# A change to a kernel

A Trainium2 kernel in Tile. Each change is traced through the code before it is run; then its result is given, and at the end why.

## The inputs

From the reference program:

~~~python
D_MODEL = 1024
BATCH = 1
SEQ = 256
DEPTH = 2
GRID_W = 64
CTX_LEN = 256
N_HEADS = 16
HEAD_DIM = D_MODEL // N_HEADS
NA_ROWS = 8
NA_COLS = 16
CONV_WIDTH = 3
FFN_HIDDEN = -(-8 * D_MODEL // (3 * 256)) * 256
EPS = 1e-6
NEG_INF = -1e30
N_MIXERS = 2
N_A = (DEPTH + 1) // 2
N_B = DEPTH // 2
A_HEADS = 4
A_DQK = D_MODEL // 8
A_DV = D_MODEL // 4
A_CHUNK = 64
A_TOK = 2 * A_HEADS * A_DQK + 2 * A_HEADS * A_DV + 2 * A_HEADS
B_HEADS = 16
B_KV_HEADS = 2
B_GROUP = B_HEADS // B_KV_HEADS
B_HD = D_MODEL // 16
B_WINDOW = 128
B_BLOCK = 128
B_TOK = (B_HEADS + 2 * B_KV_HEADS) * B_HD
ROT_DIM = B_HD // 4
ROPE_THETA = 500000.0
N_MEM = 256
M_HEADS = 4
M_HD = D_MODEL // 8
M_Q = M_HEADS * M_HD
A_IN = A_TOK + M_Q
B_IN = B_TOK + M_Q
A_OUT = A_HEADS * A_DV + M_Q
B_OUT = B_HEADS * B_HD + M_Q
D_FF = 256 * ((8 * D_MODEL // 3 + 255) // 256)
_drawn_inputs = setup_inputs
def setup_inputs(seed=0):
    out = dict(first_inputs(seed))
    for name, value in second_inputs(seed + 1).items():
        if name != "x":
            out[name + "_2"] = value
    return out
def setup_inputs(seed=0):
    import zlib
    import numpy as np
    out = dict(_drawn_inputs(seed))
    spreads = {}
    factors = {'attn_q_norm': 8.0,
     'attn_k_norm': 8.0,
     'attn_rpb': 8.0,
     'mem_norm_g_2': 8.0,
     'ffn1_norm_g_2': 4.127,
     'ffn2_norm_g_2': 4.383,
     'xa_q_norm_g_2': 8.0,
     'xa_k_norm_g_2': 8.0,
     'a_h_norm_g_2': 5.836,
     'b_q_norm_g_2': 24.637,
     'b_k_norm_g_2': 27.769,
     'b_sinks_2': 64.0}
    for name, (base, spread) in spreads.items():
        noise = np.random.default_rng([zlib.crc32(name.encode()), seed]).standard_normal(out[name].shape)
        drawn = base * np.exp(spread * noise) if base else spread * noise
        out[name] = __import__('jax').numpy.asarray(drawn.astype(out[name].dtype))
    for name, factor in factors.items():
        out[name] = (out[name] * factor).astype(out[name].dtype)
    return out
~~~

## The kernel

This version passes the check below. Parts that the changes do not touch are left out, as marked.

~~~python
from contextlib import ExitStack
from itertools import chain
import concourse.bass as bass
import concourse.tile as tile
from concourse import mybir
F32 = mybir.dt.float32
F32R = mybir.dt.float32r
I32 = mybir.dt.int32
AF = mybir.ActivationFunctionType
ALU = mybir.AluOpType
AX = mybir.AxisListType
PSUM = bass.MemoryType.PSUM
P = 128
D = 1024
KB = D // P
T = 256
# ... lines 17 to 19 left out
NEG = -1e30
# ... lines 21 to 51 left out
class WeightStream:
    UNIT = 1024
    def __init__(self, net, es, specs, raw_bufs, split_bufs, ahead):
# ... lines 55 to 58 left out
        self.raw_pool = es.enter_context(net.tc.tile_pool(name="wraw", bufs=raw_bufs))
        self.split_pool = es.enter_context(net.tc.tile_pool(name="wsplit", bufs=split_bufs))
# ... lines 61 to 63 left out
        self.raw = []
        self.ready = []
        self.width = 512
    def load(self, upto):
        while self.loaded < min(upto, len(self.specs)):
            ap, nk, ncol, _ = self.specs[self.loaded]
            raw = self.raw_pool.tile([P, self.UNIT], F32, name="wraw", tag="raw")
            self.nc.sync.dma_start(raw[:, : nk * ncol].rearrange("p (k c) -> p k c", k=nk), ap)
            self.raw.append((raw, nk, ncol))
            self.loaded += 1
    def _split(self):
        self.load(self.split + self.raw_bufs)
        raw, nk, ncol = self.raw.pop(0)
        n = nk * ncol
        v = lambda t: t[:, :n].rearrange("p (k c) -> p k c", k=nk)
        if self.specs[self.split][3]:
            self.ready.append((v(raw), None, nk, ncol))
        else:
            hi = self.split_pool.tile([P, self.UNIT], F32R, name="whi", tag="hi")
            lo = self.split_pool.tile([P, self.UNIT], F32R, name="wlo", tag="lo")
            for c0 in range(0, n, self.width):
                cs = slice(c0, min(n, c0 + self.width))
                self.nc.scalar.copy(hi[:, cs], raw[:, cs])
                self.nc.vector.tensor_tensor(lo[:, cs], raw[:, cs], hi[:, cs].bitcast(F32), ALU.subtract)
            self.ready.append((v(hi), v(lo), nk, ncol))
        self.split += 1
    def take(self):
        while self.split < len(self.specs) and self.split <= self.used + self.ahead:
            self._split()
        self.used += 1
        return self.ready.pop(0)
def wspec(w, k0, nk, c0, ncol, raw=False):
    return (w[k0 * P : (k0 + nk) * P, c0 : c0 + ncol].rearrange("(k p) c -> p k c", p=P), nk, ncol, raw)
def cols_units(w, c0, ncol, kblocks, raw=False):
    step = WeightStream.UNIT // ncol
    out = []
    i = 0
    while i < len(kblocks):
        n = 1
        while n < step and i + n < len(kblocks) and kblocks[i + n] == kblocks[i] + n:
            n += 1
        out.append(wspec(w, kblocks[i], n, c0, ncol, raw))
        i += n
    return out
# ... lines 108 to 110 left out
def ada_units(w, j, raw):
    return cols_units(w, j * 512, 512, list(range(8)), raw)
def mix_units(w, parts):
    s = []
    for ks in parts:
        ncol = max(256, WeightStream.UNIT // len(ks))
        for c0 in range(0, D, ncol):
            s += cols_units(w, c0, ncol, ks)
    return s
def ffn_units(w_in, w_out, parts):
    s = []
    for b0, b1 in parts:
        for g in range(b0 // 2, b1 // 2):
            s += cols_units(w_in, g * 256, 256, list(range(8)))
            s += cols_units(w_in, HID + g * 256, 256, list(range(8)))
        for j in range(4):
            s += cols_units(w_out, j * 256, 256, list(range(b0, b1)))
    return s
class Net:
    def __init__(self, tc, a, out, es):
# ... lines 131 to 136 left out
        self.cp = es.enter_context(tc.tile_pool(name="const", bufs=1))
        self.tp = es.enter_context(tc.tile_pool(name="tmp", bufs=8))
        self.rp = es.enter_context(tc.tile_pool(name="rows", bufs=2))
        self.sp = es.enter_context(tc.tile_pool(name="small", bufs=2))
# ... lines 141 to 146 left out
        self.ident = self.k("ident")
# ... lines 148 to 150 left out
        nc.vector.memset(self.mean, 1.0 / D)
        self.X = self.cp.tile([P, KB, T], F32, name="X")
        self.mod = self.cp.tile([P, 2, 48, 2], F32, name="mod")
        self.modA = self.cp.tile([P, 4, KB, 2], F32, name="modA")
    def banks(self, nmain, naux):
        self.psum.close()
        pool = self.tc.tile_pool
        self.pm = self.psum.enter_context(pool(name="pm", bufs=nmain, space=PSUM, reuse_waits="tile"))
        self.pa = self.psum.enter_context(pool(name="pa", bufs=naux, space=PSUM, reuse_waits="tile"))
    def half_banks(self, first):
        self.psum.close()
        self.halves = [self.psum.enter_context(ExitStack()) for _ in range(2)]
# ... lines 163 to 166 left out
    def open_half(self, i, name):
        self.halves[i].close()
        bufs = 1 if name == "pg" else 4
        self.pg[i] = self.halves[i].enter_context(
            self.tc.tile_pool(name=f"{name}{i}", bufs=bufs, space=PSUM, side=("left", "right")[i], reuse_waits="tile"))
    def p(self, name):
        lo, hi = PCOLS[name]
        return self.pk[:, lo:hi]
    def k(self, name):
        lo, hi = CCOLS[name]
# ... lines 177 to 179 left out
    def small(self, n, tag):
        return self.sp.tile([P, n], F32, name=tag, tag=tag)
    def main_bank(self):
        return self.pm.tile([P, 512], F32, name="pm", tag="pm")
    def aux_bank(self):
        return self.pa.tile([P, 512], F32, name="pa", tag="pa")
# ... lines 186 to 191 left out
        mm(ps, ah, bh, start=first, stop=False)
        mm(ps, ah, bl, start=False, stop=False)
        mm(ps, al, bh, start=False, stop=last)
    def split(self, hi, lo, src, scale=None):
        nc = self.nc
        if scale is None:
            nc.scalar.copy(hi, src)
            nc.vector.tensor_tensor(lo, src, hi.bitcast(F32), ALU.subtract)
        else:
            nc.scalar.activation(hi, src, AF.Copy, scale=scale)
            nc.vector.scalar_tensor_tensor(lo, src, scale, hi.bitcast(F32), ALU.mult, ALU.subtract)
    def newton(self, y, a, tag):
# ... lines 204 to 207 left out
        else:
            g, t = self.small(n, tag + "_g"), self.small(n, tag + "_t")
# ... lines 210 to 214 left out
    def wstat(self, pss, xh, xl, kblocks):
        done = 0
        while done < len(kblocks):
            unit = self.ws.take()
            self.wstat_unit(unit, pss, xh, xl, kblocks, done)
            done += unit[2]
    def wstat_unit(self, unit, pss, xh, xl, kblocks, done):
        hi, lo, nk, ncol = unit
        for c in range(ncol // P):
            cs = slice(c * P, (c + 1) * P)
            for kk in range(nk):
                kb = kblocks[done + kk]
                self.mm3(pss[c], hi[:, kk, cs], lo[:, kk, cs], xh[:, kb, :], xl[:, kb, :],
                         done + kk == 0, done + kk == len(kblocks) - 1)
    def xstat_steps(self, bank, tiles, xh, xl, units):
        for i, t in enumerate(tiles):
            ts = slice(t * P, (t + 1) * P)
            ps = bank[:, i * T : (i + 1) * T]
            for kb in range(KB):
                hi, lo, _, _ = units[kb // 4]
                self.mm3(ps, xh[:, kb, ts], xl[:, kb, ts], hi[:, kb % 4, :], lo[:, kb % 4, :], kb == 0, kb == KB - 1)
            yield 2.6
    def pair_unit(self, unit, pss, x2, done, nblocks):
        hi, lo, nk, ncol = unit
        for c in range(ncol // P):
            cs = slice(c * P, (c + 1) * P)
            for kk in range(nk):
                self.nc.tensor.matmul(pss[c], hi[:, kk, cs], x2[:, done + kk], start=done + kk == 0, stop=False)
            for kk in range(nk):
                self.nc.tensor.matmul(pss[c][:, 0, :], lo[:, kk, cs], x2[:, done + kk, 0, :], start=False, stop=done + kk == nblocks - 1)
    def take2(self):
        return [self.ws.take(), self.ws.take()]
    def xstat(self, bank, xh, xl):
        for _ in self.xstat_steps(bank, range(2), xh, xl, self.take2()):
            pass
    def partial(self, kblocks, yh, yl, evac, bank=None):
        j = 0
        while j < KB // 2:
            units = [self.ws.take()]
            ncol = units[0][3]
            while sum(u[2] for u in units) < len(kblocks):
                units.append(self.ws.take())
            banks = [(bank or self.main_bank)() for _ in range(ncol // T)]
            for c in range(ncol // P):
                done = 0
                for hi, lo, nk, _ in units:
                    for kk in range(nk):
                        kb = kblocks[done + kk]
                        cs = slice(c * P, (c + 1) * P)
                        self.mm3(banks[c // 2][:, (c % 2) * T : (c % 2 + 1) * T], hi[:, kk, cs], lo[:, kk, cs], yh[:, kb, :], yl[:, kb, :],
                                 done + kk == 0, done + kk == len(kblocks) - 1)
                    done += nk
# ... lines 267 to 270 left out
    def squares(self, src, acc):
        nc = self.nc
        sq = self.tmp()
        n = src.shape[-1] if len(src.shape) == 2 else src.shape[1] * src.shape[2]
        v = sq[:, :n]
        nc.scalar.activation(v if len(src.shape) == 2 else v.rearrange("p (a t) -> p a t", a=src.shape[1]), src, AF.Square)
        new = self.rp.tile([P, 512], F32, name="acc", tag="acc")
        if acc is None:
            nc.vector.tensor_copy(new[:, :n], v)
        else:
            nc.vector.tensor_tensor(new[:, :n], acc[:, :n], v, ALU.add)
        return new
    def rstd_cols(self, accs, ntile, tag):
        nc = self.nc
        ps = self.aux_bank()
        for t in range(ntile):
            for i, acc in enumerate(accs):
                nc.tensor.matmul(ps[:, t : t + 1], acc[:, t * P : (t + 1) * P], self.mean[:, 0:1],
                                 start=i == 0, stop=i == len(accs) - 1)
        m = self.small(4, "rc_m")
        nc.vector.tensor_scalar(m[:, :ntile], ps[:, :ntile], EPS, None, ALU.add)
        r = self.small(4, tag)
        self.newton(r[:, :ntile], m[:, :ntile], "rc")
        return r
    def rows_from_cols(self, r, ntile):
        nc = self.nc
        dg = self.tmp()
        for t in range(ntile):
            nc.vector.tensor_scalar(dg[:, t * P : (t + 1) * P], self.ident, r[:, t : t + 1], None, ALU.mult)
        ps = self.aux_bank()
        nc.tensor.matmul(ps[:, : ntile * P], self.ones, dg[:, : ntile * P], start=True, stop=True)
        return ps
    def rstd_rows(self, acc, ps):
# ... lines 304 to 308 left out
        R = self.rp.tile([P, T], F32, name="R", tag="R", bufs=1)
        self.newton(R, m, "rr")
        return R
    def gained(self, j, gain, x2, acc):
        for kb in (2 * j, 2 * j + 1):
            self.split(x2[:, kb, 0, :], x2[:, kb, 1, :], self.X[:, kb, :], gain[:, kb : kb + 1])
        return self.squares(self.X[:, 2 * j : 2 * j + 2, :], acc)
    def ada_start(self):
        nc = self.nc
        sil = self.sil = self.cp.tile([P, 16], F32, name="sil")
        self.ada_plan = AdaPlan()
        self.ada_pending = []
        nc.scalar.activation(sil, self.pk[:, 0:16], AF.Silu)
        self.c4 = self.cp.tile([P, KB, 4], F32R, name="c4")
        for v in range(2):
            s = sil[:, 8 * v : 8 * v + 8]
            self.split(self.c4[:, :, 2 * v], self.c4[:, :, 2 * v + 1], s)
    def ada_fast(self, layer, j):
        nc = self.nc
        ps = self.aux_bank()
        done = 0
        while done < KB:
            hi, lo, nk, _ = self.ws.take()
            for kk in range(nk):
                kb = done + kk
                nc.tensor.matmul(ps[0:4, :], self.c4[:, kb, :], hi[:, kk, :], start=kb == 0, stop=False)
                nc.tensor.matmul(ps[0:4, :], self.c4[:, kb, :], lo[:, kk, :], start=False, stop=kb == KB - 1)
            done += nk
            if done < KB:
                yield
        row = self.tmp()
        nc.scalar.copy(row[0:4, :], ps[0:4, :])
        yield
        pt = self.aux_bank()
        for b in range(4):
            nc.tensor.transpose(pt[:, 4 * b : 4 * b + 4], row[0:4, b * P : (b + 1) * P], self.ident[0:4, 0:4])
        m = self.mod[:, layer, 4 * j : 4 * j + 4, :]
        bias = self.p(f"b_ada{layer}")[:, 4 * j : 4 * j + 4, None].to_broadcast([P, 4, 2])
        col = self.small(16, "ada_col")
        nc.vector.tensor_copy(col, pt[:, :16])
# ... lines 349 to 362 stand in the diff
        ps = self.aux_bank()
        sil = self.sil.rearrange("p (v k) -> p k v", v=2)
        done = 0
        while done < KB:
            w, _, nk, _ = self.ws.take()
            for kk in range(nk):
                nc.tensor.matmul(ps[0:2, :], sil[:, done + kk, :], w[:, kk, :], start=done + kk == 0, stop=done + kk == KB - 1)
            done += nk
            if done < KB:
                yield
        row = self.tmp()
        nc.scalar.copy(row[0:2, :], ps[0:2, :])
        yield
# ... lines 376 to 415 stand in the diff
                pass
        self.ada_pending = []
    def mod_scale(self, layer, which, half):
        nv = 2 - layer * which
        hs = slice(4 * half, 4 * half + 4)
        g = self.p(("norm_mix" if which == 0 else "norm_ffn") + str(layer))[:, hs, None].to_broadcast([P, 4, nv])
        sc = self.mod[:, layer, (3 * which + 1) * 8 + 4 * half : (3 * which + 1) * 8 + 4 * half + 4, 0:nv]
        self.nc.vector.scalar_tensor_tensor(self.modA[:, 2 * layer + which, hs, 0:nv], sc, 1.0, g, ALU.add, ALU.mult)
    def mvec(self, layer, piece, kb, v):
        return self.mod[:, layer, piece * 8 + kb, v : v + 1]
    def row_stats(self, accs, keep=None):
        r = self.rstd_cols(accs, 2, "rcol")
        R = self.rows_from_cols(r, 2)[:, :T]
        if keep is not None:
            self.nc.scalar.copy(keep, R)
            return keep
        return R
    def modulate(self, layer, which, v, src, R, blocks, xh, xl):
        nc = self.nc
        a = self.modA[:, 2 * layer + which, :, :]
        i = 0
        while i < len(blocks):
            n = 1 if i < 2 else 2
            kb = blocks[i]
            t = self.tmp()[:, : n * T].rearrange("p (k t) -> p k t", k=n)
            nc.vector.tensor_tensor(t, src[:, kb : kb + n, :], R[:, None, :].to_broadcast([P, n, T]), ALU.mult)
            for c in range(n):
                nc.scalar.activation(t[:, c, :], t[:, c, :], AF.Identity, bias=self.mvec(layer, 3 * which, kb + c, v),
                                     scale=a[:, kb + c, v : v + 1])
            self.split(xh[:, kb : kb + n, :], xl[:, kb : kb + n, :], t)
            i += n
    def gated_add(self, layer, piece, kb, v, dst, ps):
        self.nc.vector.scalar_tensor_tensor(dst[:, kb, :], ps, self.mvec(layer, piece, kb, v), dst[:, kb, :], ALU.mult, ALU.add)
    def block_squares(self, src, kb, accs):
        nc = self.nc
        sq = self.tmp()[:, :T]
        nc.scalar.activation(sq, src[:, kb, :], AF.Square)
        if not accs:
            return [sq]
        if kb == KB - 1:
            return accs + [sq]
        new = self.rp.tile([P, 512], F32, name="acc1", tag="acc")[:, :T]
        nc.vector.tensor_tensor(new, accs[0], sq, ALU.add)
        return [new]
    def ffn(self, xh, xl, sh, sl, parts, evac, between):
        nc = self.nc
        first = True
        k8 = list(range(8))
        for part, (b0, b1) in enumerate(parts):
            for g in range(b0 // 2, b1 // 2):
                gate = [self.main_bank() for _ in range(2)]
                up = [self.main_bank() for _ in range(2)]
                if first:
                    units = [self.ws.take() for _ in range(4)]
                    for v in range(2):
                        vs = slice(v * T, (v + 1) * T)
                        for i, dst in enumerate((gate, up)):
                            for h in range(2):
                                self.wstat_unit(units[2 * i + h], [d[:, vs] for d in dst], xh[:, :, vs], xl[:, :, vs], k8, 4 * h)
                else:
                    self.wstat(gate, xh, xl, k8)
                    between("hid", g, 0)
                    self.wstat(up, xh, xl, k8)
                for c in range(2):
                    blk = 2 * g + c - b0
                    sg = self.tmp()
                    nc.scalar.activation(sg, gate[c], AF.Silu)
                    s = self.tmp()
                    nc.vector.tensor_tensor(s, up[c], sg, ALU.mult)
                    self.split(sh[:, blk, :], sl[:, blk, :], s)
# ... lines 486 to 490 left out
            if part == len(parts) - 1:
                for v in range(2):
                    vs = slice(v * T, (v + 1) * T)
                    for j in range(4):
                        ps = [self.main_bank()[:, :T] for _ in range(2)]
                        self.wstat(ps, sh[:, :, vs], sl[:, :, vs], kall)
                        for c in range(2):
                            evac(part, j, c, ps[c], v)
            else:
                for j in range(4):
                    ps = [self.main_bank() for _ in range(2)]
                    self.wstat(ps, sh, sl, kall)
# ... lines 503 to 506 left out
    def ffn_pairs(self, hp, x2, rows, evac, first):
        nc = self.nc
        s2 = hp.tile([P, HB, 2, T], F32R, name="s2")
        wide = lambda tag, bufs: hp.tile([P, 4, T], F32, name=tag, tag=tag, bufs=bufs)
        two = lambda t: t.rearrange("p (c t) -> p c t", c=2)
        self.half_banks(first)
        self.ws.width = WeightStream.UNIT
        env = {}
        def hidden(g, ps):
# ... lines 516 to 519 left out
            if rows is not None:
                nc.vector.tensor_tensor(h, h, env["R"][:, None, :].to_broadcast([P, 4, T]), ALU.mult)
# ... lines 522 to 529 left out
        behind = iter(())
        ps = self.group_banks()
        for g in range(HB // 2):
            after = None
            for u in range(4):
                unit = self.ws.take()
                self.pair_unit(unit, [ps[:, u // 2 * 2 + c] for c in range(2)], x2, u % 2 * 4, KB)
                next(behind, None)
# ... lines 538 to 541 left out
            behind = hidden(g, ps)
            next(behind)
            if g < HB // 2 - 1:
                ps = after if after is not None else self.group_banks()
        for j in range(4):
            if j % 2 == 0:
                i = self.turn
                self.turn = 1 - i
                self.open_half(i, "po")
            pss = [self.pg[i].tile([P, 2, T], F32, name="po", tag="po") for _ in range(2)]
            done = 0
            while done < HB:
                unit = self.ws.take()
                self.pair_unit(unit, pss, s2, done, HB)
                next(behind, None)
                done += unit[2]
            for c in range(2):
                evac(2 * j + c, pss[c])
        self.ws.width = 512
ADA_FIRST = (0, 2, 1, 3)
ADA_DIRECT = (0, 2)
ADA_UNITS = {("conv", 0, 1): 2, ("conv", 0, 2): 4}
ADA_UNITS.update({("conv", g, n): 2 for g in range(1, 4) for n in range(3)})
ADA_UNITS.update({("hid", g, n): 2 for g in range(10) for n in range(2)})
# ... lines 566 to 579 stand in the diff
    k8 = list(range(8))
    for i in range(2):
        s += ada_units(w[0], ADA_FIRST[i], ADA_FIRST[i] in ADA_DIRECT)
    for k0 in (0, 4):
        for c0 in (1024, 2048):
            s += cols_units(a["conv_w_in"], c0, 256, k8[k0 : k0 + 4])
        if k0 == 0:
            for i in range(2, 4):
                s += ada_units(w[0], ADA_FIRST[i], ADA_FIRST[i] in ADA_DIRECT)
    plan = AdaPlan()
    for g in range(4):
        for n, c0 in enumerate((1024, 2048, 0)):
# ... lines 592 to 600 stand in the diff
            up = cols_units(a["ffn_w_in"][0], HID + g * 256, 256, k8)
            if g == 0:
                s += gate + up + plan.specs(w, "hid", g, 0)
            else:
                s += gate + plan.specs(w, "hid", g, 0) + up
            s += plan.specs(w, "hid", g, 1)
        for v in range(1 + (part == len(FFN0_PARTS) - 1)):
            for j in range(4):
                s += cols_units(a["ffn_w_out"][0], j * 256, 256, list(range(b0, b1)))
                if part == 0:
                    s += plan.specs(w, "out", j)
    for q in range(4):
        for c0 in (0, 1024, 2048):
            s += cols_units(a["attn_w_qkv"], c0 + q * 256, 256, list(range(8)))
    s += mix_units(a["attn_w_out"], [[0, 1, 2, 3]])
    for c0 in (0, 256):
        s += cols_units(a["mem_w_kv"], c0, 256, list(range(8)))
    s += mix_units(a["attn_w_out"], [[4, 5], [6, 7]])
    for c0 in (512, 768):
        s += cols_units(a["mem_w_kv"], c0, 256, list(range(8)))
    s += ffn_units(a["ffn_w_in"][1], a["ffn_w_out"][1], [(0, HB)])
    full = [(0, HB)]
    s += ffn_units(a["ffn1_w_in"][0], a["ffn1_w_out"][0], full)
    wa = a["a_w_in"]
    for c0 in (3080, 3336):
        s += cols_units(wa, c0, 256, list(range(8)))
    s.append(wspec(wa, 0, 8, 3072, 8))
    for h in range(4):
        for c0 in ((0, 512) if h == 0 else (256, 768) if h == 2 else ()) + (1024, 2048):
            s += cols_units(wa, c0 + (h * 256 if c0 in (1024, 2048) else 0), 256, list(range(8)))
# ... lines 631 to 634 left out
    for c0 in (1280, 1536, 1024, 0, 256, 512, 768):
        s += cols_units(wb, c0, 256, list(range(8)))
# ... lines 637 to 639 left out
def conv_block(net):
    nc, tc = net.nc, net.tc
    xh, xl = net.xh, net.xl
    both = (net.X, net.C)
    vsl = (slice(0, T), slice(T, 2 * T))
    k8 = list(range(8))
    early = ExitStack()
    xr = early.enter_context(tc.tile_pool(name="xr", bufs=1)).tile([P, KB, 512], F32, name="xr")
    chunk = {j: net.ada_direct(0, j) if j in ADA_DIRECT else net.ada_fast(0, j) for j in ADA_FIRST}
    def units(i, n):
        for _ in range(n):
            next(chunk[ADA_FIRST[i]], None)
    def diagonal(v):
        acc = None
        for j in range(4):
            acc = net.squares(both[v][:, 2 * j : 2 * j + 2, :], acc)
        r = net.rstd_cols([acc[:, :T], acc[:, T:]], 2, "rcol")
        dg = net.tmp()[:, :T]
        for t in range(2):
            nc.vector.tensor_scalar(dg[:, t * P : (t + 1) * P], net.ident, r[:, t : t + 1], None, ALU.mult)
        return dg
    def normalise(v, dg):
        R = net.aux_bank()[:, :T]
        nc.tensor.matmul(R, net.ones, dg, start=True, stop=True)
        for j in range(4):
            nc.vector.tensor_tensor(xr[:, 2 * j : 2 * j + 2, vsl[v]], both[v][:, 2 * j : 2 * j + 2, :],
                                    R[:, None, :].to_broadcast([P, 2, T]), ALU.mult)
    def modulate(half):
        net.mod_scale(0, 0, half)
        a = net.modA[:, 0, :, :]
        for kb in range(4 * half, 4 * half + 4):
            t = net.tmp()
            for v in range(2):
                nc.scalar.activation(t[:, vsl[v]], xr[:, kb, vsl[v]], AF.Identity, bias=net.mvec(0, 0, kb, v), scale=a[:, kb, v : v + 1])
            net.split(xh[:, kb, :], xl[:, kb, :], t)
    net.ws.load(2)
    net.load_halves(net.C, net.a["ctxT"])
    dx = diagonal(0)
    units(0, 2)
    normalise(0, dx)
    dc = diagonal(1)
    units(0, 2)
    normalise(1, dc)
    units(1, 4)
    units(0, 1)
    units(1, 1)
    modulate(0)
    first = [net.ws.take() for _ in range(2)]
    units(2, 4)
    units(3, 4)
    units(2, 1)
    units(3, 1)
    pcu = [[net.main_bank() for _ in range(2)] for _ in range(2)]
    for i in range(2):
        net.wstat_unit(first[i], pcu[i], xh, xl, k8, 0)
    modulate(1)
    early.close()
    for i in range(2):
        net.wstat_unit(net.ws.take(), pcu[i], xh, xl, k8, 4)
    with tc.tile_pool(name="hid0", bufs=1) as hp, tc.tile_pool(name="ada", bufs=2) as net.adap:
        sh = hp.tile([P, 12, 512], F32R, name="sh")
        sl = hp.tile([P, 12, 512], F32R, name="sl")
        with tc.tile_pool(name="conv", bufs=1) as zp:
            zs = [zp.tile([P, 2, T + 2], F32, name=f"z{i}") for i in range(2)]
# ... lines 704 to 706 left out
            for g in range(4):
                if g == 0:
                    pc, pu = pcu
                else:
                    pc = [net.main_bank() for _ in range(2)]
                    net.wstat(pc, xh, xl, k8)
                    net.ada_at("conv", g, 0)
                    pu = [net.main_bank() for _ in range(2)]
                    net.wstat(pu, xh, xl, k8)
                net.ada_at("conv", g, 1)
                pb = [net.main_bank() for _ in range(2)]
                net.wstat(pb, xh, xl, k8)
                for c in range(2):
                    kb = 2 * g + c
                    z = zs[c]
                    cs = net.tmp()
                    nc.scalar.copy(cs, pc[c])
                    v = lambda t: t.rearrange("p (a t) -> p a t", a=2)
                    nc.vector.tensor_tensor(z[:, :, 1 : T + 1], v(pu[c]), v(cs), ALU.mult)
                    t = net.tmp()
                    nc.scalar.activation(v(t), z[:, :, 0:T], AF.Copy, scale=cw[:, kb : kb + 1])
                    nc.vector.scalar_tensor_tensor(v(t), z[:, :, 1 : T + 1], cw[:, 8 + kb : 9 + kb], v(t), ALU.mult, ALU.add)
                    nc.vector.scalar_tensor_tensor(v(t), z[:, :, 2 : T + 2], cw[:, 16 + kb : 17 + kb], v(t), ALU.mult, ALU.add)
                    y = net.tmp()
# ... lines 731 to 749 stand in the diff
            for i in range(2) if v is None else (v,):
                net.gated_add(0, 5, kb, i, both[i], ps[:, vsl[i]] if v is None else ps)
                if part == len(FFN0_PARTS) - 1:
                    state[i] = net.block_squares(both[i], kb, state.get(i, []))
                    if kb == KB - 1:
                        if i == 0:
                            net.ada_flush()
                            for half in range(2):
                                net.mod_scale(1, 0, half)
                        net.modulate(1, 0, i, both[i], net.row_stats(state[i]), k8, xh[:, :, vsl[i]], xl[:, :, vsl[i]])
        net.ffn(xh, xl, sh, sl, FFN0_PARTS, evac, net.ada_at)
WAIT = object()
RATIO_ATT = 0.54
RATIO_TAIL = 0.6
RATIO_A = 0.5
RATIO_B = 1.3
COST_B = 1.5
def weave(main, side, ratio):
    done = [0.0, 0.0]
    seq = [main, side]
    live = [True, True]
    waits = 0
    other = False
    while any(live):
# ... lines 774 to 776 left out
        c = next(seq[i], None)
# ... lines 778 to 782 left out
        elif c is not WAIT:
            done[i] += c
def head_rstd(net, banks, heads, hd, tag, rc=None):
    nc = net.nc
    n = len(banks) * heads
    ss = net.small(n, tag + "_s")
    for i, b in enumerate(banks):
        sq = net.tmp()[:, : heads * hd]
        nc.scalar.activation(sq if len(b.shape) == 2 else sq.rearrange("p (t c) -> p t c", t=b.shape[1]), b, AF.Square)
        nc.vector.tensor_reduce(ss[:, i * heads : (i + 1) * heads], sq.rearrange("p (h d) -> p h d", h=heads), AX.X, ALU.add)
    r = net.small(n, tag + "_r")
# ... lines 794 to 796 left out
    else:
        t = rc.shape[1]
        rc2 = net.small(t, tag + "_q")
        nc.vector.tensor_tensor(rc2, rc, rc, ALU.mult)
        spread = lambda x: x[:, None, :, None].to_broadcast([P, len(banks), t, heads // t])
# ... lines 802 to 808 left out
def head_scale(net, dst, src, r, heads, hd):
    net.nc.vector.tensor_tensor(dst.rearrange("p (h d) -> p h d", h=heads), src.rearrange("p (h d) -> p h d", h=heads),
                                r[:, :, None].to_broadcast([P, heads, hd]), ALU.mult)
def attention_block(net):
    nc, tc, a = net.nc, net.tc, net.a
    xh, xl = net.xh, net.xl
    k8 = list(range(8))
    net.ctx_pool.close()
    net.banks(3, 5)
    with ExitStack() as es:
        op = es.enter_context(tc.tile_pool(name="attn1", bufs=1))
        heads_pool = es.enter_context(ExitStack())
        ap = heads_pool.enter_context(tc.tile_pool(name="attn", bufs=2))
# ... lines 822 to 824 left out
        bias_tile = op.tile([P, NBIAS + 1, T], F32, name="bias")
        nc.gpsimd.memset(bias_tile[:, NBIAS, :], 0.0)
        def load_bias(i):
            if i < 32:
                nc.sync.dma_start(bias_tile[:, i % NBIAS, :], a["bias"][i // 4 * 2 + i % 2, i // 2 % 2])
# ... lines 830 to 835 left out
        def project(q4):
# ... lines 837 to 840 left out
            qb = net.main_bank()
# ... lines 842 to 846 left out
            kb = [net.main_bank()]
            yield from net.xstat_steps(kb[0], (0, 1), xh, xl, ku)
            pt = net.aux_bank()
            for t in range(2):
                for pr in range(2):
                    nc.tensor.transpose(pt[:, pr * T + t * P : pr * T + (t + 1) * P],
                                        qn[:, t * T + pr * P : t * T + (pr + 1) * P], net.ident)
            net.split(qh, ql, pt.rearrange("p (a t) -> p a t", a=2), gq)
            vb = []
            if q4 == 0:
                vu = net.take2()
                vb.append(net.main_bank())
                yield from net.xstat_steps(vb[0], (0, 1), xh, xl, vu)
                kb.append(net.aux_bank())
            else:
                kb.append(net.main_bank())
# ... lines 863 to 865 left out
            for i in range(2):
                kn.append(net.tmp())
                head_scale(net, kn[i], kb[i], kr[:, i, :], 8, 64)
            if q4 > 0:
                vu = net.take2()
                vb.append(net.main_bank())
                yield from net.xstat_steps(vb[0], (0, 1), xh, xl, vu)
            vb.append(net.main_bank())
            yield from net.xstat_steps(vb[1], (2, 3), xh, xl, vu)
            for pr in range(2):
                pt = net.aux_bank()
                for t in range(4):
                    nc.tensor.transpose(pt[:, t * P : (t + 1) * P],
                                        kn[t // 2][:, (t % 2) * T + pr * P : (t % 2) * T + (pr + 1) * P], net.ident)
                net.split(kh[:, pr, :], kl[:, pr, :], pt, gk)
            vh = ap.tile([P, 4, T], F32R, name="vh", tag="vh", bufs=1)
            vl = ap.tile([P, 4, T], F32R, name="vl", tag="vl", bufs=1)
# ... lines 883 to 886 left out
        def attend(q4):
            kh, kl, qh, ql, vh, vl = quarter[q4]
            exs, pts = {}, {}
            def scores(j):
                pr, t = divmod(j, 2)
                qs = slice(t * P, (t + 1) * P)
                banks = [net.aux_bank() for _ in range(2)]
                for i, (q, k) in enumerate(((qh, kh), (qh, kl), (ql, kh))):
                    for e in range(2):
                        rs = slice(64 * e, 64 * e + 64)
                        nc.tensor.matmul(banks[e], q[rs, pr, qs], k[rs, pr, :], start=i == 0, stop=i == 2)
                for e in range(2):
# ... lines 899 to 902 left out
                    st = net.small(4, "at_s")
# ... lines 904 to 906 left out
                    nc.scalar.activation(ex, lg, AF.Exp, bias=st[:, 1:2], scale=-1.0, accum_out=st[:, 2:3])
# ... lines 908 to 913 left out
            def turn(j, e):
# ... lines 915 to 918 left out
                pp = net.aux_bank()
                for b in range(4):
                    nc.tensor.transpose(pp[:, b * P : (b + 1) * P], ex[:, b * P : (b + 1) * P], net.ident)
                qs = slice(t * P, (t + 1) * P)
                net.split(pts[e][0][:, :, qs], pts[e][1][:, :, qs], pp.rearrange("p (b q) -> p b q", b=4))
            def values(pr, e):
                pth, ptl = pts[e]
                o = net.aux_bank()[:, :T]
                vs = slice(pr * P, (pr + 1) * P)
                for b in range(4):
                    net.mm3(o, vh[:, b, vs], vl[:, b, vs], pth[:, b, :], ptl[:, b, :], b == 0, b == 3)
                rs = slice(64 * e, 64 * e + 64)
# ... lines 931 to 943 left out
        for _ in project(0):
# ... lines 945 to 947 left out
        x2, m2 = (net.xp.tile([P, KB * 512], F32R, name=n, tag=n).rearrange("p (k a t) -> p k a t", k=KB, a=2) for n in ("xh", "xl"))
        mh, ml = m2[:, :, 0, :], m2[:, :, 1, :]
        r = memory_in(net, mh, ml)
        sq = {"accs": []}
        def add(j, bank, squares=False):
            for c in range(2):
                net.gated_add(1, 2, 2 * j + c, 0, net.X, bank[:, c * T : (c + 1) * T])
                if squares:
                    sq["accs"] = net.block_squares(net.X, 2 * j + c, sq["accs"])
# ... lines 957 to 963 left out
        for _ in net.partial([6, 7], oh, ol, lambda j, b: add(j, b, True)):
            pass
        accs = sq["accs"]
    mkp = net.es.enter_context(tc.tile_pool(name="memv", bufs=1, side="right", reuse_waits="tile"))
    net.mvh = mkp.tile([P, 2, 512], F32R, name="mvh")
    net.mvl = mkp.tile([P, 2, 512], F32R, name="mvl")
    nx2 = net.open_x()
    for half in range(2):
        net.mod_scale(1, 1, half)
    rx = net.rstd_cols(accs, 2, "rcol")
    values = memory_values(net, mh, ml, r)
    for _ in range(3):
        next(values)
    net.modulate(1, 1, 0, net.X, net.rows_from_cols(rx, 2)[:, :T], k8, x2[:, :, 0, :], x2[:, :, 1, :])
    for _ in values:
        pass
    with tc.tile_pool(name="hid1", bufs=1, reuse_waits="tile") as hp:
        g1 = net.p("ffn1_g0")
        st = {"acc": None}
        def evac(kb, ps):
            for i in range(2):
                net.gated_add(1, 5, kb, 0, net.X, ps[:, i, :])
# ... lines 986 to 992 left out
    acc = None
# ... lines 994 to 999 left out
        acc = net.squares(m, acc)
    return net.rstd_cols([acc[:, :T], acc[:, T:]], 2, "mcol")
def memory_keys(net, mh, ml, r):
    nc = net.nc
    kns = []
    for half in range(2):
        bank = net.main_bank()
        net.xstat(bank, mh, ml)
        kr = head_rstd(net, [bank], 4, P, "mk", r[:, :2])
        kns.append(net.tmp())
        head_scale(net, kns[half], bank, kr[:, 0, :], 4, P)
        yield 5.2
    for half in range(2):
        pts = net.aux_bank()
        for t in range(2):
            for h in range(2):
                nc.tensor.transpose(pts[:, h * T + t * P : h * T + (t + 1) * P],
                                    kns[half][:, t * T + h * P : t * T + (h + 1) * P], net.ident)
        nc.scalar.copy(net.mk[:, 2 * half : 2 * half + 2, :], pts.rearrange("p (h m) -> p h m", h=2))
        yield 0.4
def memory_values(net, mh, ml, r):
    for half in range(2):
        bank = (net.aux_bank if half else net.main_bank)()
        yield from net.xstat_steps(bank, range(2), mh, ml, net.take2())
        for t in range(2):
            cs = slice(half * T, (half + 1) * T)
            net.split(net.mvh[:, t, cs], net.mvl[:, t, cs], bank[:, t * T : (t + 1) * T], r[:, t : t + 1])
def ffn2(net, x2, acc, gain, first, last=False, rope=False):
# ... lines 1028 to 1030 left out
    with tc.tile_pool(name="hid", bufs=1) as hp:
        if rope:
            rope_tables(net, hp)
        def evac(kb, ps):
            x = net.X[:, kb, :]
# ... lines 1036 to 1072 left out
    net.mq = (qh, ql, gc, rq)
    yield 0.5
def memory_heads(net, mp, yh, yl):
    nc = net.nc
    qh, ql, gc, rq = net.mq
    exs, pts, kk = {}, {}, {}
    def keys(h):
        kk[h] = (mp.tile([P, T], F32R, name="mkh", tag="mkh", bufs=2), mp.tile([P, T], F32R, name="mkl", tag="mkl", bufs=2))
        net.split(kk[h][0], kk[h][1], net.mk[:, h, :], gc)
    def scores(h):
# ... lines 1083 to 1094 left out
        for t in range(2):
            nc.scalar.activation(ex[:, t * T : (t + 1) * T], s[:, t * T : (t + 1) * T], AF.Exp,
                                 bias=st[:, 2 + t : 3 + t], scale=r2[:, t : t + 1], accum_out=st[:, 4 + t : 5 + t])
# ... lines 1098 to 1118 left out
    for step in range(6):
# ... lines 1120 to 1142 left out
    for _ in net.partial(ks, yh, yl, add, net.aux_bank):
        pass
    return nx2, st["acc"]
def mixer_a(net, x2, acc, gain):
    nc, tc = net.nc, net.tc
    xh, xl = x2[:, :, 0, :], x2[:, :, 1, :]
    net.banks(4, 4)
    k8 = list(range(8))
    with tc.tile_pool(name="mixa", bufs=1) as mp:
# ... lines 1152 to 1154 left out
        done = set()
# ... lines 1156 to 1169 left out
        def gates(rc):
            gp = net.main_bank()
            hi, lo, _, _ = net.ws.take()
# ... lines 1173 to 1177 left out
            pt = net.aux_bank()
# ... lines 1179 to 1220 left out
        with tc.tile_pool(name="mixm", bufs=1) as mm:
# ... lines 1222 to 1267 left out
            def heads():
# ... lines 1269 to 1273 left out
                for h in range(4):
# ... lines 1275 to 1321 left out
                    pt = net.aux_bank()
# ... lines 1323 to 1333 left out
def rope_tables(net, mp):
# ... lines 1335 to 1353 left out
    hi = mp.tile([P, 16], F32, name="hi16")
# ... lines 1355 to 1361 left out
    cs = mp.tile([P, 32], F32, name="cs")
# ... lines 1363 to 1371 left out
    net.cos, net.sin = v(16), v(0)
def mixer_b(net, x2, acc, gain):
    nc, tc = net.nc, net.tc
    xh, xl = x2[:, :, 0, :], x2[:, :, 1, :]
    net.banks(4, 4)
    with tc.tile_pool(name="mixb", bufs=1) as mp:
# ... lines 1378 to 1380 left out
        done = set()
# ... lines 1382 to 1414 left out
                w = [mp.tile([P, 2, heads, 16], F32, name="rp", tag=f"rp{i}{heads}", bufs=2) for i in range(2)]
# ... lines 1416 to 1421 left out
        with tc.tile_pool(name="mixm", bufs=1) as mm:
# ... lines 1423 to 1430 left out
            def project():
# ... lines 1432 to 1449 left out
                def queries(pair, qn):
                    for i in range(2):
# ... lines 1452 to 1455 left out
                        pt = net.aux_bank()
# ... lines 1457 to 1549 left out
def network(tc, a, out, es):
    net = Net(tc, a, out, es)
    nc = net.nc
    net.ws = WeightStream(net, es, stream_specs(a), 5, 4, 2)
    net.load_halves = lambda dst, src: [nc.sync.dma_start(dst[:, 4 * h : 4 * h + 4, :], src[512 * h : 512 * h + 512, :].rearrange("(k p) t -> p k t", p=P))
                               for h in range(2)]
    net.load_halves(net.X, a["xT"])
    net.mk = net.cp.tile([P, 4, T], F32, name="mk")
    net.x_pool = es.enter_context(ExitStack())
    net.xp = net.x_pool.enter_context(tc.tile_pool(name="xp", bufs=1))
    net.xh = net.xp.tile([P, KB * 512], F32R, name="xh", tag="xh").rearrange("p (k t) -> p k t", k=KB)
    net.xl = net.xp.tile([P, KB * 512], F32R, name="xl", tag="xl").rearrange("p (k t) -> p k t", k=KB)
    net.ctx_pool = es.enter_context(ExitStack())
    cpool = net.ctx_pool.enter_context(tc.tile_pool(name="ctx", bufs=1))
    net.C = cpool.tile([P, KB, T], F32, name="C")
    net.ada_start()
    conv_block(net)
    def open_x():
        net.xp2 = es.enter_context(tc.tile_pool(name="xp2", bufs=1, side="right", reuse_waits="tile"))
        return net.next_x()
    def next_x():
        return net.xp2.tile([P, KB, 2, T], F32R, name="x2", tag="x2")
    net.open_x = open_x
    net.next_x = next_x
    x2, acc = attention_block(net)
    net.rope = net.cp.tile([P, 32], F32, name="rope")
    x2, acc = ffn2(net, x2, acc, net.p("mix_g0"), 1, rope=True)
    x2, acc = mixer_a(net, x2, acc, net.p("ffn2_g0"))
    x2, acc = ffn2(net, x2, acc, net.p("ffn1_g1"), 0)
    x2, acc = ffn2(net, x2, acc, net.p("mix_g1"), 1)
    x2, acc = mixer_b(net, x2, acc, net.p("ffn2_g1"))
    ffn2(net, x2, acc, None, 0, last=True)
def host_arrays(inputs):
# ... lines 1583 to 1593 left out
        lo, hi = PCOLS[name]
# ... lines 1595 to 1614 left out
    for n in ("q", "k"):
        g = f[f"b_{n}_norm_g_2"][0]
        half = np.concatenate([np.ones(16, np.float32), g[16:]])
# ... lines 1618 to 1636 left out
    col = np.arange(64)
# ... lines 1638 to 1644 left out
    bias = np.where(ok[cl[:, None], cl[None, :]][None], rpb[:, dr, dc[cl[:, None], cl[None, :]]], np.float32(NEG))
# ... lines 1646 to 1674 left out
~~~

## The check

Each version is built for the chip and then run in the instruction-level simulator with its race detector on. The run must end, and the outputs must be finite and agree with the reference within bounds. A version can fail by a data race, a semaphore race, a deadlock, NaN or inf, wrong values, a read of memory that it has not written, or a refusal by the build. The simulator fills memory that was never written with NaN and refuses most reads of bytes that still belong to an earlier tile. Tile gives a tile its slot at its first write; tiles of one tag take their slots in the order in which the code first writes them, while other ready work may be reordered; a deadlock over slots is found when the kernel is built. The race detector takes semaphore waits and drains, with what follows from them, as order. Queue order serves between TensorE's matmuls and transposes, except in the row-tile case below; on another engine it does not order a compute instruction's write after an earlier compute instruction's read, whatever the distance. It also counts as data races, when nothing orders them, two engines on one PSUM bank and 32-partition quadrant, reads included; two matmuls from different row tiles of one tiling mode into one bank and quadrant; and two Pool instructions in which different Q7 cores both read or both write the same 16 partitions, the cores being counted from each operand's start partition. A wait on an engine's compute instruction covers its earlier compute instructions. Most reads of SBUF or PSUM bytes last written under another tensor's name are refused, padding included.

## Change 1, to the kernel above

~~~diff
--- before.py
+++ after.py
@@ -349,14 +349,12 @@
         cv = col.rearrange("p (b v s) -> p b v s", b=4, v=2)
         nc.vector.tensor_tensor(m, cv[:, :, :, 0], cv[:, :, :, 1], ALU.add)
         nc.vector.tensor_tensor(m, m, bias, ALU.add)
-    def mod_chunk(self, layer, j, vecs):
-        bias = self.p(f"b_ada{layer}")[:, 4 * j : 4 * j + 4, None].to_broadcast([P, 4, vecs])
-        return self.mod[:, layer, 4 * j : 4 * j + 4, 0:vecs], bias
     def ada_columns(self, layer, j, row):
         pt = self.aux_bank()
         for b in range(4):
             self.nc.tensor.transpose(pt[:, 2 * b : 2 * b + 2], row[0:2, b * P : (b + 1) * P], self.ident[0:2, 0:2])
-        m, bias = self.mod_chunk(layer, j, 2)
+        bias = self.p(f"b_ada{layer}")[:, 4 * j : 4 * j + 4, None].to_broadcast([P, 4, 2])
+        m = self.mod[:, layer, 4 * j : 4 * j + 4, :]
         self.nc.vector.tensor_tensor(m, pt[:, :8].rearrange("p (b v) -> p b v", b=4), bias, ALU.add)
     def ada_direct(self, layer, j):
         nc = self.nc
@@ -376,40 +374,34 @@
         self.ada_columns(layer, j, row)
     def ada_slow(self, layer, j, vecs):
         nc = self.nc
-        accs = [self.adap.tile([P, 512], F32, name="ada_acc", tag=f"acc{v}") for v in range(vecs)]
-        done = 0
-        while done < KB:
-            w, _, nk, _ = self.ws.take()
-            for kk in range(nk):
-                kb = done + kk
-                for v, eng in zip(range(vecs), (nc.vector, nc.gpsimd)):
-                    c = self.sil[:, 8 * v + kb : 8 * v + kb + 1]
-                    if kb == 0:
-                        eng.tensor_scalar(accs[v], w[:, kk, :], c, None, ALU.mult)
-                    elif v == 0:
-                        eng.scalar_tensor_tensor(accs[v], w[:, kk, :], c, accs[v], ALU.mult, ALU.add)
-                    else:
-                        t = self.adap.tile([P, 512], F32, name="ada_t", tag="t")
-                        eng.tensor_scalar(t, w[:, kk, :], c, None, ALU.mult)
-                        eng.tensor_tensor(accs[v], accs[v], t, ALU.add)
-            done += nk
+        accs = [self.adap.tile([P, D], F32, name="ada_acc", tag=f"acc{v}") for v in range(vecs)]
+        for kb in range(KB):
+            w = self.ws.take()[0][:, 0, :]
+            for v in range(vecs):
+                c = self.sil[:, 8 * v + kb : 8 * v + kb + 1]
+                if kb == 0:
+                    nc.vector.tensor_scalar(accs[v], w, c, None, ALU.mult)
+                else:
+                    nc.vector.scalar_tensor_tensor(accs[v], w, c, accs[v], ALU.mult, ALU.add)
             yield
-        col = self.small(8, "ada_sum")
+        col = self.small(16, "ada_sum")
         for v in range(vecs):
-            pt = self.aux_bank()
-            for b in range(4):
-                nc.tensor.transpose(pt[:, b * P : (b + 1) * P], accs[v][:, b * P : (b + 1) * P], self.ident)
-            nc.vector.tensor_reduce(col[:, 4 * v : 4 * v + 4], pt.rearrange("p (b k) -> p b k", b=4), AX.X, ALU.add)
-        m, bias = self.mod_chunk(layer, j, vecs)
-        nc.vector.tensor_tensor(m, col[:, : 4 * vecs].rearrange("p (v b) -> p b v", b=4), bias, ALU.add)
+            for h in range(2):
+                pt = self.aux_bank()
+                for b in range(4):
+                    nc.tensor.transpose(pt[:, b * P : (b + 1) * P], accs[v][:, (4 * h + b) * P : (4 * h + b + 1) * P], self.ident)
+                o = 8 * v + 4 * h
+                nc.vector.tensor_reduce(col[:, o : o + 4], pt.rearrange("p (b k) -> p b k", b=4), AX.X, ALU.add)
+        bias = self.p(f"b_ada{layer}")[:, 8 * j : 8 * j + 8, None].to_broadcast([P, 8, vecs])
+        nc.vector.tensor_tensor(self.mod[:, layer, 8 * j : 8 * j + 8, 0:vecs], col[:, : 8 * vecs].rearrange("p (v b) -> p b v", b=8), bias, ALU.add)
     def ada_at(self, *step):
         self.ada_pending = [g for g in self.ada_pending if next(g, WAIT) is None]
-        for layer, j, i in self.ada_plan.at(step):
-            if i == 0:
-                self.ada_chunk = self.ada_slow(layer, j, ada_vecs(layer, j))
-            next(self.ada_chunk)
-            if i == 3:
-                self.ada_pending.append(self.ada_chunk)
+        for layer, j, kb in self.ada_plan.at(step):
+            if kb == 0:
+                self.ada_piece = self.ada_slow(layer, j, ada_vecs(layer, j))
+            next(self.ada_piece)
+            if kb == KB - 1:
+                self.ada_pending.append(self.ada_piece)
     def ada_flush(self):
         for g in self.ada_pending:
             for _ in g:
@@ -566,14 +558,14 @@
 ADA_UNITS.update({("out", j): 4 for j in range(4)})
 class AdaPlan:
     def __init__(self):
-        chunks = [(0, j) for j in range(4, 12)] + [(1, j) for j in range(12)]
-        self.units = iter([(layer, j, i) for layer, j in chunks for i in range(4)])
+        pieces = [(0, j) for j in range(2, 6)] + [(1, j) for j in range(6)]
+        self.units = iter([(layer, j, kb) for layer, j in pieces for kb in range(KB)])
     def at(self, step):
         return [next(self.units) for _ in range(ADA_UNITS.get(step, 0))]
     def specs(self, w, *step):
-        return [ada_units(w[layer], j, True)[i] for layer, j, i in self.at(step)]
+        return [wspec(w[layer], kb, 1, j * D, D, True) for layer, j, kb in self.at(step)]
 def ada_vecs(layer, j):
-    return 2 if layer == 0 or j < 4 else 1
+    return 2 if layer == 0 or j < 2 else 1
 def stream_specs(a):
     s = []
     w = a["w_ada"]
@@ -592,9 +584,8 @@
             if g > 0 or n == 2:
                 s += cols_units(a["conv_w_in"], c0 + g * 256, 256, k8)
             s += plan.specs(w, "conv", g, n)
-    for v in range(2):
-        for g in range(4):
-            s += cols_units(a["conv_w_out"], g * 256, 256, k8)
+    for g in (0, 1, 2, 3, 2, 3):
+        s += cols_units(a["conv_w_out"], g * 256, 256, k8)
     for part, (b0, b1) in enumerate(FFN0_PARTS):
         for g in range(b0 // 2, b1 // 2):
             gate = cols_units(a["ffn_w_in"][0], g * 256, 256, k8)
@@ -731,19 +722,24 @@
                     nc.vector.tensor_tensor(y, pb[c], t, ALU.mult)
                     net.split(sh[:, kb, :], sl[:, kb, :], y)
                 net.ada_at("conv", g, 2)
+            accs = [[], []]
+            def conv_out(g, streams):
+                cs = slice(streams[0] * T, (streams[-1] + 1) * T)
+                ps = [net.main_bank()[:, : T * len(streams)] for _ in range(2)]
+                net.wstat(ps, sh[:, :, cs], sl[:, :, cs], k8)
+                for c in range(2):
+                    for i, v in enumerate(streams):
+                        net.gated_add(0, 2, 2 * g + c, v, both[v], ps[c][:, vsl[i]])
+                        accs[v] = net.block_squares(both[v], 2 * g + c, accs[v])
+            net.ada_flush()
+            for g in range(2):
+                conv_out(g, (0, 1))
+            for half in range(2):
+                net.mod_scale(0, 1, half)
             for v in range(2):
-                accs = []
-                for g in range(4):
-                    ps = [net.main_bank()[:, :T] for _ in range(2)]
-                    net.wstat(ps, sh[:, :, vsl[v]], sl[:, :, vsl[v]], k8)
-                    for c in range(2):
-                        net.gated_add(0, 2, 2 * g + c, v, both[v], ps[c])
-                        accs = net.block_squares(both[v], 2 * g + c, accs)
-                if v == 0:
-                    net.ada_flush()
-                    for half in range(2):
-                        net.mod_scale(0, 1, half)
-                net.modulate(0, 1, v, both[v], net.row_stats(accs), k8, xh[:, :, vsl[v]], xl[:, :, vsl[v]])
+                for g in range(2, 4):
+                    conv_out(g, (v,))
+                net.modulate(0, 1, v, both[v], net.row_stats(accs[v]), k8, xh[:, :, vsl[v]], xl[:, :, vsl[v]])
         state = {}
         def evac(part, j, c, ps, v):
             kb = 2 * j + c
~~~

### Trace

1. The diff, hunk by hunk.
 - `mod_chunk` goes. `ada_columns` builds `bias` and `m` itself, [P, 4, 2] of `self.mod`.
 - `ada_slow` handles a piece of 1024 columns, one k-block per weight unit. Tags `acc0`/`acc1` in `adap` grow to [P, D], tag `t` goes, GpSimd goes, and `ada_sum` grows to 16 columns. It takes two aux banks per vector.
 - `ada_at` counts `kb` up to `KB - 1`.
 - `AdaPlan` lists pieces, and `specs` gives [P, 1, 1024] raw units. `ada_vecs` uses `j < 2`.
 - `stream_specs` orders `conv_w_out` as (0, 1, 2, 3, 2, 3).
 - `conv_block` gets `conv_out`. Groups 0 and 1 run both streams together, groups 2 and 3 run one stream at a time, and two lists `accs[0]`, `accs[1]` run side by side. They use `rp` tag `acc`, main banks and `tmp`.

2. `ada_columns`: `bias` and `m` are what `mod_chunk(layer, j, 2)` returned, since `self.mod` has a last dimension of 2. Same bytes; closed.

3. Does the piece plan use up the same units? Old: 20 chunks × 4 = 80. New: 4 + 6 pieces, × 8 = 80. `ADA_UNITS` asks 2 + 4 + 18 = 24 in conv, 40 in `hid` and 16 in `out`: 80. Both the stream and the consumer walk the same iterator in the same step order. The direct and fast chunks j = 0..3 of 512 columns cover columns 0..2047, which are pieces 0 and 1 of layer 0; the plan starts at piece 2. The counts agree.

4. Shapes of the new unit: `wspec(w[layer], kb, 1, j * D, D, True)` takes rows kb·128.. and 1024 columns, so nk·ncol = 1024 = `UNIT`. `_split` gives `v(raw)` as [P, 1, 1024], and `[:, 0, :]` is [P, 1024], equal to `accs[v]`. At kb = 0 `tensor_scalar` writes the whole accumulator; at kb = 1..7 `scalar_tensor_tensor` updates it. All operands are fp32 in SBUF on Vector with a [P, 1] scalar, which is legal.

5. The tail of `ada_slow`: for v, h the transposes take column blocks 4h + b, and the reduce writes `col[:, 8v + 4h : +4]`. The last is v = 1, h = 1, columns 12..15 of 16. With vecs = 1 only columns 0..7 are written and only those are read. Each transpose gives rows = columns of the weight, and the sum over the free axis is the contraction over partitions. `self.mod[:, layer, 8j : 8j + 8]` reaches 48 at j = 5. One PSUM input per reduce. Holds.

6. `ada_at` over conv: the 24 units make exactly three whole pieces, j = 2, 3, 4. At kb = 7 the generator has yielded and is put in `ada_pending`; the next call, or `ada_flush`, runs it to the end. `gated_add(0, 2, ...)` reads piece 2 and `mod_scale(0, 1, half)` reads piece 4; `modulate(0, 1, ...)` reads piece 3. `net.ada_flush()` now stands before all of these. Closed.

7. Space: `adap` was three tags × 2 × 2 KiB = 12 KiB (acc0, acc1, t) and is now 2 × 2 × 4 KiB = 16 KiB, 4 KiB more. The constants of the left-out lines keep the total from being formed. The large printed tiles (`X`, `tmp`, `wraw`, `wsplit`, `xh`/`xl`, `C`, `sh`/`sl`, `zs`, `ada`, `mk`, `rows`) come to about 8 + 16 + 20 + 32 + 32 + 8 + 48 + 4 + 16 + 4 + 5 = 193 KiB, below the roughly 208 KiB that the Trainium skill's page on SBUF gives as usable.

8. Weight order of `conv_out`: groups 0, 1 once each for both streams, then v = 0 with 2, 3 and v = 1 with 2, 3. That is 0, 1, 2, 3, 2, 3, as the stream gives. Each `wstat` takes two units of 4 k-blocks. For two streams `ps` is 512 columns, one bank; `cs` is 0..512. For one stream `ps[c][:, vsl[0]]` is columns 0..255 with `cs` at v·T. Right.

9. Do the two running sums fit the slots of tag `acc`? `block_squares` says `new = self.rp.tile([P, 512], F32, name="acc1", tag="acc")[:, :T]`, then `tensor_tensor(new, accs[0], sq, ALU.add)`. The pool is `tile_pool(name="rows", bufs=2)` and the call sets no `bufs`, so there are two slots. Trips by hand, g = 0 and 1:
 - kb = 0: v = 0 returns `[sq]`, v = 1 returns `[sq]`. Both are `tmp` tiles; no `acc` slot is taken.
 - kb = 1, v = 0: A0 is written into one slot from the `tmp` tile. v = 1: B0 is written into the other slot.
 - kb = 2, v = 0: A1 is first written by an add that reads A0. It needs a slot. A0's slot is freed only after this very add, its last reader. B0's slot is freed only after the v = 1 add at kb = 2, which writes B1.
 
 B1 is of the same tag and comes after A1 in the order of first writes, so it cannot take a slot before A1. Nothing can free either slot.

10. Could the earlier form have met this? It ran one stream through all four groups, so only the old sum and the new one lived: two slots. In `evac`, `state[i]` squares are formed only in the last part, where `ffn` runs `for v` outside `for j`, again one chain at a time. The interleaving is new. Earlier `acc` tiles from `diagonal` have their last readers in `squares` or `rstd_cols`, long before, and only affect which slot A0 and B0 get.

11. Could the output alias its input in the slot? A0' and A0 are separate tiles from separate `tile()` calls, and a release depends on all accessors, so the add is an accessor of A0 and must finish before its slot passes on. It does not close the suspicion; the cycle stands.

12. `tmp` has 8 slots; at kb = 1 only the two kb = 0 squares and the current one live. No second cycle. Removing the GpSimd work leaves no wait behind, as Tile makes the waits.

13. Weighing: the ada rewrite, the stream order and the bank shapes hold up. The certain fault is that three `acc` tiles must be live at kb = 2 of the joint groups while the tag has two slots. It does not depend on schedule, and slot allocation finds it when the kernel is built, before anything runs. Lesser risk: the 4 KiB of SBUF growth. The forecast is a deadlock over the slots of tag `acc`.

Verdict before the run: it deadlocks (chance of passing: 4 in 100).

### Result

The version deadlocked.

~~~text
DeadlockException: Deadlock detected!
Tile acc1_1668 (needed by I-1669, InstTensorTensor from kernel.py::450) is waiting for a slot of tag 'acc' of pool 'rows' (bufs=2); all of that tag's slots are held by acc1_1592, acc1_1597.
Tile whi_2334 (needed by I-2336, InstTensorCopy from kernel.py::86) is waiting for a slot of tag 'hi' of pool 'wsplit' (bufs=4); all of that tag's slots are held by whi_1970, whi_2002, whi_2100, whi_2108.
Tile wraw_2418 (needed by I-2419, InstDMACopy from kernel.py::71) is waiting for a slot of tag 'raw' of pool 'wraw' (bufs=5); all of that tag's slots are held by wraw_2114, wraw_2116, wraw_2332, wraw_2342, wraw_2408.
If the tiles on a line above must be live at the same time, raise bufs= for their tag or give some of them another tag.
  line 1668, in kernel: build(nc, arrays)
  line 1660, in build: with tile.TileContext(nc) as tc, ExitStack() as es:
~~~

## Trying a fix

Step 9 found this fault. acc1_1592 and acc1_1597 are the two streams' sums from kb = 1, filling both slots of tag acc; acc1_1668 is stream 0's sum at kb = 2. The hi and raw lines likely show waits behind it.

~~~diff
--- before.py
+++ after.py
@@ -447,5 +447,5 @@
         if kb == KB - 1:
             return accs + [sq]
-        new = self.rp.tile([P, 512], F32, name="acc1", tag="acc")[:, :T]
+        new = self.rp.tile([P, 512], F32, name="acc1", tag="acc")[:, :T] if kb == 1 else accs[0]
         nc.vector.tensor_tensor(new, accs[0], sq, ALU.add)
         return [new]
~~~

Each stream takes one acc tile at kb = 1 and adds into it in place up to kb = 6. Two streams thus need exactly the two slots, and no SBUF is added. The add reads and writes the same addresses, as the accumulators in ada_slow do. The last square still stands apart at kb = 7. What remains is a fault the deadlock hid, such as the 4 KiB growth of adap or a left-out caller in another block order. Chance of passing: 87 in 100.

The patched version passed the check.

The run confirms the in-place sum: the deadlock is gone, values agree, and the 4 KiB growth of `adap` fits. It was not run on a chip. The patch cures the fault: one `acc` tile per stream replaces the old and new pair, and the joint groups stay. Each sum already waited for the one before it, so no printed overlap is given up. The forecast's left-out caller in another block order was a guess.

## Why change 1 failed

The deciding rule is the check's: tiles of one tag get their slots at first write, in code order, and a slot passes on only after its tile's last use. A sum that draws a new tile at every block therefore needs a free slot beside its own old tile and the tile of each other live sum. Before the change one stream's sums finished before the other's began, so one old and one new tile fitted in `bufs=2`.

On a chip. The build stops while the instructions are being ordered, so no program exists and nothing reaches a chip.

The trace in hindsight. The forecast was right, by the true cause. Step 9 decided it: it counted A0 and B0 into the two slots and found A1 at kb 2 with none.

The counts recompute: 24, 40 and 16 units make 80, and step 7's terms add to 193. Step 7 left the full space total open because of left-out constants. The patched version keeps the 4 KiB growth of `adap` and adds no tile, so that lesser risk is settled as no fault. Its pass also supports the closings of steps 2 to 6, 8 and 12. Step 9 stopped at the joint groups. In group 2, stream 0 would also want three tiles, its old and new sum beside stream 1's held one; no run reached that with the unpatched sums.

To carry over. When a change interleaves two running sums that were computed one after the other, go through the first writes in code order and, at each, count the old and new tile of the chain that moves and the tile that each other live chain holds against the `bufs` of their shared tag.
